# A change to a kernel

A Trainium2 kernel in raw Bass. Each change is traced through the code before it is run; then its result is given, and at the end why.

## The inputs

From the reference program:

~~~python
D_MODEL = 1024
BATCH = 1
SEQ = 1024
DEPTH = 1
DEC_BATCH = 8
DEC_SEQ = 1
PAST_LEN = 4096
PAGE_SIZE = 128
MLA_HEADS = 8
Q_LORA = 384
KV_LORA = 256
QK_NOPE = 64
QK_ROPE = 32
V_HEAD = 64
Q_BLOCK = 128
RET_HEADS = 4
RET_DK = 128
RET_DV = 256
RET_CHUNK = 128
PEER_HEADS = 8
N_KEYS = 128
N_EXPERTS = N_KEYS * N_KEYS
PEER_DQ = 256
PEER_TOPK = 16
PEER_BLOCK = 128
ROPE_BASE = 10000.0
EPS = 1e-6
IN_WIDTH = Q_LORA + KV_LORA + QK_ROPE + 2 * RET_HEADS * RET_DK + 2 * RET_HEADS * RET_DV + 2 * D_MODEL
kernel_name = 'hybrid_mla_retention_peer_step'
_drawn_inputs = setup_inputs
def setup_inputs(seed: int = 0) -> dict:
    key = jax.random.key(seed)
    ks = jax.random.split(key, 24)
    f32 = jnp.float32
    n_pages = PAST_LEN // PAGE_SIZE
    n_phys = (DEC_BATCH * n_pages * 5) // 4
    def nrm(k, shape, scale):
        return jax.random.normal(k, shape, f32) * scale
    def gain(k, shape):
        return 1.0 + 0.02 * jax.random.normal(k, shape, f32)
    page_table = jax.random.permutation(ks[5], n_phys)[: DEC_BATCH * n_pages].reshape(DEC_BATCH, n_pages).astype(jnp.int32)
    return {
        'x_prompt': nrm(ks[0], (BATCH, SEQ, D_MODEL), 1.0),
        'x_sample': nrm(ks[1], (DEC_BATCH, DEC_SEQ, D_MODEL), 1.0),
        'cache_ckv': nrm(ks[2], (DEPTH, n_phys, PAGE_SIZE, KV_LORA), 1.0),
        'cache_krope': nrm(ks[3], (DEPTH, n_phys, PAGE_SIZE, QK_ROPE), 1.0),
        'state_ret': nrm(ks[4], (DEPTH, DEC_BATCH, RET_HEADS, RET_DK, RET_DV), RET_DK ** -0.5),
        'page_table': page_table,
        'attn_norm_g': gain(ks[6], (DEPTH, D_MODEL)),
        'w_in': nrm(ks[7], (DEPTH, D_MODEL, IN_WIDTH), D_MODEL ** -0.5),
        'q_norm_g': gain(ks[8], (DEPTH, Q_LORA)),
        'w_uq': nrm(ks[9], (DEPTH, Q_LORA, MLA_HEADS * (QK_NOPE + QK_ROPE)), Q_LORA ** -0.5),
        'kv_norm_g': gain(ks[10], (DEPTH, KV_LORA)),
        'w_uk': nrm(ks[11], (DEPTH, KV_LORA, MLA_HEADS, QK_NOPE), KV_LORA ** -0.5),
        'w_uv': nrm(ks[12], (DEPTH, KV_LORA, MLA_HEADS, V_HEAD), KV_LORA ** -0.5),
        'ret_norm_g': gain(ks[13], (DEPTH, RET_HEADS * RET_DV)),
        'w_oa': nrm(ks[14], (DEPTH, MLA_HEADS * V_HEAD, D_MODEL), (MLA_HEADS * V_HEAD) ** -0.5),
        'w_ob': nrm(ks[15], (DEPTH, RET_HEADS * RET_DV, D_MODEL), (RET_HEADS * RET_DV) ** -0.5),
        'w_out': nrm(ks[16], (DEPTH, D_MODEL, D_MODEL), D_MODEL ** -0.5),
        'ffn_norm_g': gain(ks[17], (DEPTH, D_MODEL)),
        'peer_w_q': nrm(ks[18], (DEPTH, D_MODEL, PEER_HEADS * PEER_DQ), D_MODEL ** -0.5),
        'peer_sub_keys': nrm(ks[19], (DEPTH, 2, PEER_HEADS, N_KEYS, PEER_DQ // 2), (PEER_DQ // 2) ** -0.5),
        'peer_u': nrm(ks[20], (DEPTH, N_EXPERTS, D_MODEL), D_MODEL ** -0.5),
        'peer_v': nrm(ks[21], (DEPTH, N_EXPERTS, D_MODEL), PEER_HEADS ** -0.5),
        'final_norm_g': gain(ks[22], (D_MODEL,)),
    }
def setup_inputs(seed=0):
    import zlib
    import numpy as np
    out = dict(_drawn_inputs(seed))
    spreads = {}
    factors = {'cache_krope': 2.79,
     'q_norm_g': 8.0,
     'kv_norm_g': 2.738,
     'ret_norm_g': 10.425,
     'final_norm_g': 7.679,
     'ffn_norm_g': 4.343}
    for name, (base, spread) in spreads.items():
        noise = np.random.default_rng([zlib.crc32(name.encode()), seed]).standard_normal(out[name].shape)
        drawn = base * np.exp(spread * noise) if base else spread * noise
        out[name] = __import__('jax').numpy.asarray(drawn.astype(out[name].dtype))
    for name, factor in factors.items():
        out[name] = (out[name] * factor).astype(out[name].dtype)
    return out
~~~

## The kernel

This version passes the check below. Parts that the changes do not touch are left out, as marked.

~~~python
from contextlib import ExitStack
import numpy as np
import concourse.bass as bass
from concourse import mybir
ALU = mybir.AluOpType
ACT = mybir.ActivationFunctionType
F32 = mybir.dt.float32
I32 = mybir.dt.int32
U32 = mybir.dt.uint32
AX = mybir.AxisListType.X
ds = bass.ds
P = 128
EPS = 1e-6
ROPE_BASE = 10000.0
TOPK = 16
NEG = -1e30
# ... lines 17 to 21 left out
        self.sem, self.per = sem, per
    def wait(self, eng, t, k=None):
        value = t * self.per + (self.per if k is None else k)
        if isinstance(value, int) and value <= 0:
            return
        eng.wait_ge(self.sem, value)
class Link:
    def __init__(self, sem):
        self.sem, self.k = sem, 0
# ... lines 31 to 34 left out
    def mark(self, ins):
        ins.then_inc(self.sem, 1)
        self.k += 1
# ... lines 38 to 40 left out
    def __init__(self, filled, drained, order, banks, blocks, before=None):
        self.filled, self.drained, self.banks, self.before, self.blocks = filled, drained, banks, before, blocks
# ... lines 43 to 49 left out
    def bank(self, t, name, i=0):
# ... lines 51 to 60 left out
    def wait_drained(self, eng, t, name, i=0):
        if t >= 0:
            eng.wait_ge(self.drained, self.at[t, name][i] + 1)
def program(nc, a, out, const):
    _, SEQ, D = a["x_prompt"].shape
    NB = a["x_sample"].shape[0]
    _, NPHYS, PAGE, KVL = a["cache_ckv"].shape
    ROPE = a["cache_krope"].shape[3]
    _, _, RH, RDK, RDV = a["state_ret"].shape
    NPAGES = a["page_table"].shape[1]
# ... lines 71 to 74 left out
    _, _, PH, NK, PD = a["peer_sub_keys"].shape
    assert PAGE == P and NK == P and PD == P and RDK == P and D == 1024 and NB == 8
    HD = NOPE + ROPE
    T = SEQ // P
    KC = D // P
    QC = QL // P
    SCALE = float(HD) ** -0.5
# ... lines 82 to 113 left out
    with ExitStack() as ctx:
        def sb(name, words, dt=F32):
            return ctx.enter_context(nc.sbuf_tensor(name, [P, words], dt))
        def sem(name):
            return ctx.enter_context(nc.semaphore(name))
        def signal(name, per=1):
            return Signal(sem(name), per)
        def grid(ap, n):
            return ap.rearrange("p (a b) -> p a b", a=n)
        ident = sb("ident", P)
# ... lines 124 to 140 left out
        KV = sb("KV", max(NH * SEQ, NPAGES * KVL) + max(T * NH * VH, NPAGES * ROPE + 3072))
        VAT = max(NH * SEQ, NPAGES * KVL)
# ... lines 143 to 147 left out
        px = sb("px", D)
# ... lines 149 to 151 left out
        pg = [sb(f"pg{i}", P) for i in range(2)]
# ... lines 153 to 157 left out
        WK = sb("WK", max(4 * D, NPAGES * P) + 8)
# ... lines 159 to 187 left out
        i0, i1 = sb("i0", P), sb("i1", P)
        gs = sb("gs", 2 * PH)
# ... lines 190 to 207 left out
        p_owner = decay_t[0:NB, 0:P]
        p_rank = decay_t[0:TOPK, P:2 * P]
        p_sel = decay_t[:, 2 * P:2 * P + NB + TOPK]
        p_tmp = decay_t[:, 3 * P:4 * P]
        p_idf, p_wt, p_dots, p_ga, p_gb, p_coef = (q_decay[:, i * PH:(i + 1) * PH] for i in range(6))
        p_selc = q_decay[:, P:P + PH * NB]
        p_id = pe_id[T % 2][:, 0:PH]
        p_x = t2
        p_u = [rows[:, i * D:(i + 1) * D] for i in range(4)] + [WK[:, i * D:(i + 1) * D] for i in range(4)]
        p_v = [KV[:, i * D:(i + 1) * D] for i in range(7)] + [xt[:, :]]
        PS = ctx.enter_context(nc.psum_tensor("PS", [P, 8 * 512], F32))
        bank = [PS[:, i * 512:(i + 1) * 512] for i in range(8)]
# ... lines 220 to 245 left out
        A = Jobs(sem("act_filled"), sem("act_drained"), a_order, bank[0:3], blocks)
# ... lines 247 to 253 left out
        AS = Jobs(sem("s_act_filled"), sem("s_act_drained"), [(0, n, c) for n, c in s_names], bank[0:2], blocks, A)
        DS = Jobs(sem("s_dve_filled"), sem("s_dve_drained"), [(0, "out", 2), (0, "pscore", 4)], [PS[:, 4 * 512:6 * 512]],
# ... lines 256 to 274 left out
        x2_normed = signal("x2_normed")
        q_rstd_in = signal("q_rstd_in")
# ... lines 277 to 282 stand in the diff
        pdl = Link(sem("expert_steps"))
        gate_pool, gate_dve, gate_pe, gate_sp = (sem(f"{e}_passed") for e in ("pool", "dve", "pe", "sp"))
        row_in = [sem(f"row_arrived{i}") for i in range(RING)]
        u_used = signal("u_used", P)
        v_pe_used = signal("v_pe_used")
        v_dve_used = signal("v_dve_used")
        NPAIR = PH * TOPK
        on_pe = []
        for n in range(T * NPAIR):
            turn = (n + LAG) % NPAIR // 2
            busy = n + LAG < (T - 1) * NPAIR and any(a <= turn < b for a, b in VECTOR_TURNS)
            last = (n + LAG - (T - 1) * NPAIR) // 2
# ... lines 295 to 298 left out
        pe_before = [sum(on_pe[:n]) for n in range(T * NPAIR + 1)]
        dve_before = [n - pe_before[n] for n in range(T * NPAIR + 1)]
        STEPS = T * NPAIR + LAG
        turns = []
        for s in range(STEPS):
            turns += [("u", s)] if s < T * NPAIR else []
# ... lines 305 to 312 left out
        def wait_row_free(eng, i):
# ... lines 314 to 318 left out
            elif on_pe[n]:
                eng.wait_ge(v_pe_used.sem, pe_before[n + 1])
            else:
                eng.wait_ge(v_dve_used.sem, dve_before[n + 1])
# ... lines 323 to 339 left out
        s_setup = sem("s_setup")
        s_flat = sem("s_flat")
# ... lines 342 to 348 stand in the diff
        s_max = signal("s_max")
        s_mrow = signal("s_mrow")
# ... lines 351 to 364 left out
        p_built = sem("p_built")
        p_spread = sem("p_spread")
# ... lines 367 to 373 stand in the diff
        p_summed = sem("p_summed")
        block = ctx.enter_context(nc.Block())
# ... lines 376 to 386 left out
        def sp_rope(sp, t):
            q_roped.wait(sp, t - 1)
            sp.dma_start(ropeb[:, :], const["rope"][ds(t * P, P), :]).then_inc(rope_in.sem, 16)
        def sp_residual(sp, t):
# ... lines 391 to 393 left out
            else:
                sp.dma_start(xr[t % 2][:, :], a["x_prompt"][0][ds(t * P, P), :]).then_inc(xr_in.sem, 16)
        def sp_front(sp, t, sample=False):
            if not sample:
                committed.wait(sp, t - 1)
# ... lines 399 to 420 left out
        def sp_store_y(sp, t, n=P):
            y_ready.wait(sp, t)
            dst = (out["y_p"][0][ds(t * P, P), :] if n == P else out["y_s"].rearrange("b s d -> (b s) d"))
            sp.dma_start(dst, xr[t % 2][0:n, :]).then_inc(y_stored, 16)
# ... lines 425 to 428 left out
        turned = [KV[:, VAT + PAGE_SLOTS * P + i * 1152:VAT + PAGE_SLOTS * P + (i + 1) * 1152] for i in range(2)]
        def scores_at(b):
            return 4 * 512 if b % 2 == 0 else 0
        def krope_at(g):
            i = g % PAGE_SLOTS
            return KV[:, VAT + i * 4 * ROPE:VAT + (i + 1) * 4 * ROPE]
        def s_state_buf(b):
            at_ = VAT + NPAGES * ROPE + b % 3 * RH * RDV
            return KV[:, at_:at_ + RH * RDV]
        def sp_sample(sp):
            pv_done.wait(sp, T - 1)
            def load_state(b):
                sp.dma_start(s_state_buf(b).rearrange("p (h e) -> p h e", h=RH),
                             a["state_ret"][0][ds(b, 1)].rearrange("o h d e -> d (o h) e")).then_inc(s_state_in[b % 3], 16)
            def load_pages(g):
                _, numbers = nc.values_load_multi_w_load_instructions(
                    pages_reg[0:1, 4 * g:4 * g + 4], engines=[mybir.EngineType.SP], min_val=0, max_val=NPHYS - 1)
                if g >= PAGE_SLOTS:
                    sp.wait_ge(s_pv.sem, g - PAGE_SLOTS + 1)
                for k, page in enumerate(numbers):
                    sp.dma_start(page_at(g)[:, k * KVL:(k + 1) * KVL],
                                 a["cache_ckv"][0][ds(page, 1)].rearrange("o p c -> (o p) c")).then_inc(s_pages[g % PAGE_SLOTS], 16)
# ... lines 451 to 457 stand in the diff
                if b + 2 < NB:
                    s_oret.wait(sp, b - 1)
# ... lines 460 to 479 left out
        def _(sp):
            n = 0
            for dst, src in ((ident[:, :], const["ident"]), (decay_t[:, :], const["decay"]), (q_decay[:, :], const["q_decay"]),
# ... lines 483 to 490 left out
                sp.dma_start(dst, src).then_inc(const_in, 16)
                n += 16
            with nc.allow_non_contiguous_dma("gains are read once, one value per partition"):
                for dst, src in ((attn_gain_t, a["attn_norm_g"]), (q_gain_t, a["q_norm_g"]), (ret_gain_t, a["ret_norm_g"])):
                    sp.dma_start(dst[:, :], src[0].rearrange("(k p) -> p k", p=P)).then_inc(const_in, 16)
# ... lines 496 to 517 left out
        def pool_gathers(pool):
            for i, (kind, n) in enumerate(turns):
                t, m = divmod(n, NPAIR)
                if kind == "u" and m == 0:
                    chosen.wait(pool, t)
                wait_row_free(pool, i)
                pool.indirect_dma_start(row_slot(kind, n), None, a["peer_u" if kind == "u" else "peer_v"][0],
                                        bass.IndirectOffsetOnAxis(ap=pe_id[t % 2][:, m:m + 1], axis=0)
                                        ).then_inc(row_in[i % RING], 16)
        @block.gpsimd
        def _(pool):
            nc.gpsimd.memset(state[:, :], 0.0).then_inc(zeroed, 1)
# ... lines 530 to 539 stand in the diff
                return min(pairs, (i + 1) * pairs // FRONT_YIELDS)
            done = 0
            for turns, share in shares:
# ... lines 543 to 546 left out
        def beside(front, experts, pairs, shares=None):
            names, done = [], 0
            for i, at_ in enumerate(front):
                upto = dealt(i, pairs, shares)
                names.append((at_, upto - done))
# ... lines 552 to 603 left out
        def pe_front(pe, t, sample=False):
# ... lines 605 to 721 left out
            def turned_queries(i):
                J.wait_drained(pe, tj, "wq", i)
                transposes(J, tj, pe, "pqT", i, [z[:, (4 * i + k) * P:(4 * i + k + 1) * P] for k in range(4)])
            def key_scores(i):
                DD.may_fill(pe, tj, "pscore", i)
                J.wait_drained(pe, tj, "pqT", i)
# ... lines 728 to 730 left out
                        last = nc.tensor.matmul(DD.bank(tj, "pscore", i)[:, (2 * c + k) * P:(2 * c + k + 1) * P],
                                                WK[:, q * P:(q + 1) * P], keys_t[:, g * P:(g + 1) * P], start=True, stop=True)
# ... lines 733 to 749 left out
        def pe_sample(pe):
# ... lines 751 to 755 left out
            last.then_inc(AS.filled, 1)
# ... lines 757 to 761 left out
            nc.tensor.transpose(AS.bank(0, "qrT")[0:ROPE, NH * NB:(NH + 1) * NB], knat[0:NB, NOPE:HD],
                                ident[0:NB, 0:NB]).then_inc(AS.filled, 1)
# ... lines 764 to 783 left out
            for i in range(4):
# ... lines 785 to 789 left out
                last.then_inc(AS.filled, 1)
            AS.wait_drained(pe, 0, "ukT", 3)
# ... lines 792 to 796 left out
            last.then_inc(AS.filled, 1)
            AS.wait_drained(pe, 0, "qabs")
            pe.wait_ge(s_ret_sum, 1)
        def pe_sample_attention(pe):
            def score(b, c):
# ... lines 802 to 806 left out
                at_ = scores_at(b) + c * P
# ... lines 808 to 824 left out
            def maxima(b):
                s_max.wait(pe, b)
                nc.tensor.transpose(bank[6][0:1, 256:256 + P], mx[:, 0:1], ident[:, :]).then_inc(s_mrow.sem, 1)
            def max_column(b):
                s_rowm.wait(pe, b)
                nc.tensor.matmul(bank[6][:, 384:385], rowm4, ident[0:1, 0:1], start=True, stop=True).then_inc(s_mcol.sem, 1)
            def totals(b):
                s_exp.wait(pe, b)
                nc.tensor.matmul(bank[6][:, 392:393], sel4, sums[:, 0:1], start=True, stop=False)
                nc.tensor.matmul(bank[6][:, 392:393], pnew4, ident[0:1, 0:1], start=False, stop=True).then_inc(s_l_filled.sem, 1)
# ... lines 835 to 872 left out
        def pe_experts(pe):
            for step in range(STEPS):
                n = step - LAG
                if n >= 0 and on_pe[n]:
                    first = n - n % NPAIR
                    start, stop = pe_before[n] == pe_before[first], pe_before[n + 1] == pe_before[first + NPAIR]
                    diag_ready.wait(pe, 0, pe_before[n + 1])
                    wait_row(pe, "v", n)
                    if start:
                        sums_read.wait(pe, n // NPAIR - 1)
# ... lines 883 to 885 left out
                    last.then_inc(v_pe_used.sem, 1)
# ... lines 887 to 889 left out
        def _(pe):
# ... lines 891 to 898 left out
            experts = pe_experts(pe)
            beside(pe_front(pe, 0), experts, 0)
# ... lines 901 to 921 stand in the diff
            if load_at[t, name, i][1] == 4:
                yield name
# ... lines 924 to 930 left out
        def act_copy(dst, scale=1.0):
            return lambda b: nc.scalar.activation(dst, b, ACT.Copy, scale=scale)
        def act_gained(act, J, tj, name, i, dst, gain, count=4):
            J.wait_filled(act, tj, name, i)
            b = J.bank(tj, name, i)
            for k in range(count):
                g = count * i + k
                last = nc.scalar.activation(dst[:, g * P:(g + 1) * P], b[:, k * P:(k + 1) * P], ACT.Copy,
                                            scale=gain[:, g:g + 1])
            last.then_inc(J.drained, 1)
        def act_x_load(act, t):
            A.wait_drained(act, t - 1, "wq", 3)
# ... lines 943 to 945 left out
            else:
                act.dma_start(xload, a["x_prompt"][0][ds(t * P, P), :]).then_inc(x_in.sem, 16)
# ... lines 948 to 956 left out
        def act_branch(act, J, t, tj):
            for i in range(2):
# ... lines 959 to 962 left out
                nc.scalar.activation(z[:, D + i * BW:D + (i + 1) * BW], b[:, 0:BW], ACT.Copy).then_inc(J.drained, 1)
# ... lines 964 to 969 left out
        def act_front(act, t, sample=False):
# ... lines 971 to 975 left out
            act_drain(act, J, tj, "ckT", 0, lambda b: nc.scalar.activation(t2[:, 3 * P:5 * P], b[:, 0:2 * P], ACT.Copy))
# ... lines 977 to 982 left out
            for i in range(NU):
                if i == 1:
                    act_drain(act, J, tj, "rqT", 0, lambda b: nc.scalar.activation(rqt, b, ACT.Copy))
                    if not sample:
                        act_drain(act, J, tj, "rkT", 0, lambda b: nc.scalar.activation(rkt, b, ACT.Copy, scale=float(RDK) ** -0.5))
# ... lines 988 to 997 left out
            def normed():
                ret_rstd.wait(act, t)
                for h in range(RH):
                    nc.scalar.activation(oret[:, h * RDV:(h + 1) * RDV], oret[:, h * RDV:(h + 1) * RDV], ACT.Identity,
                                         bias=rstat[:, RH + h:RH + h + 1],
                                         scale=rstat[:, 3 * RH + h:3 * RH + h + 1]).then_inc(ret_normed.sem, 1)
# ... lines 1004 to 1012 left out
            else:
# ... lines 1014 to 1028 left out
                for i in range(2):
                    act_drain(act, J, tj, "qT", i, lambda b: nc.scalar.activation(qt[0:HD, 4 * i * P:4 * (i + 1) * P], b[0:HD, :], ACT.Copy))
# ... lines 1031 to 1048 left out
            act_drain(act, J, tj, "ovT", 0, lambda b: nc.scalar.activation(t2[:, 0:512], b, ACT.Copy))
# ... lines 1050 to 1055 left out
            for i in range(2):
                act_drain(act, J, tj, "mT", i, lambda b: nc.scalar.activation(t2[:, 4 * i * P:4 * (i + 1) * P], b, ACT.Copy, scale=0.5))
# ... lines 1058 to 1060 left out
            for i in range(2):
                act_drain(act, J, tj, "x2T", i, lambda b: nc.scalar.activation(xt[:, 4 * i * P:4 * (i + 1) * P], b, ACT.Copy))
            yield "x2"
            DD = DS if sample else DJ
            def turned(i):
                act_drain(act, J, tj, "pqT", i, lambda b: nc.scalar.activation(WK[:, 4 * i * P:4 * (i + 1) * P], b, ACT.Copy))
            def scored(i):
                act_drain(act, DD, tj, "pscore", i, lambda b: nc.scalar.activation(
                    wide.rearrange("p (c g k) -> p c g k", c=2, g=PH)[:, :, 2 * i:2 * i + 2],
                    b[:, 0:4 * P].rearrange("p (c g k) -> p c g k", c=2, g=2), ACT.Copy))
            for i in range(4):
                if i > 0:
                    turned(i - 1)
                yield "wq"
                act.wait_ge(w_used, used_through(t, "wq", i))
                b = J.bank(tj, "wq", i)
                if i >= 2:
                    J.wait_drained(act, tj, "wq", i - 2)
# ... lines 1079 to 1081 left out
                nc.scalar.activation(z[:, i * BW:(i + 1) * BW], b[:, 0:BW], ACT.Copy).then_inc(J.drained, 1)
                if i > 0:
                    scored(i - 1)
                yield "wq"
            if not sample:
                act_x_load(act, t + 1)
            turned(3)
            yield "pqT"
            scored(3)
            yield "top"
# ... lines 1092 to 1098 stand in the diff
            yield "end"
        junk = WK[:, 3 * D:4 * D]
        def act_sample(act):
            act_drain(act, AS, 0, "qnT", 0, lambda b: nc.scalar.activation(psq[0:NOPE, 0:NH * NB], b[0:NOPE, 0:NH * NB], ACT.Copy))
            AS.wait_filled(act, 0, "qrT")
            nc.scalar.activation(nkr[0:ROPE, :], AS.bank(0, "qrT")[0:ROPE, NH * NB:(NH + 1) * NB], ACT.Copy)
            for j in range(4):
                last = nc.scalar.activation(qr4[32 * j:32 * (j + 1), :], AS.bank(0, "qrT")[0:ROPE, 0:NH * NB], ACT.Copy)
            last.then_inc(AS.drained, 1)
# ... lines 1108 to 1111 left out
            for i in range(4):
                act_drain(act, AS, 0, "ukT", i, lambda b: nc.scalar.activation(ukt[0:NOPE, 4 * i * P:4 * (i + 1) * P], b[0:NOPE, :], ACT.Copy))
            AS.wait_filled(act, 0, "qabs")
            nc.scalar.activation(qabs[:, :], AS.bank(0, "qabs")[:, 0:2 * NH * NB], ACT.Copy)
# ... lines 1116 to 1120 left out
            last.then_inc(AS.drained, 1)
# ... lines 1122 to 1128 left out
        def act_sample_attention(act):
            AS.wait_drained(act, 0, "qabs")
            act.wait_ge(s_setup, 1)
            def stage_queries(b):
                s_sc_filled.wait(act, b - 2)
                nc.scalar.activation(qsc[b % 2].rearrange("p (k m) -> p k m", k=9)[:, :, 0:NH],
                                     qrep.rearrange("p (k h b) -> p k h b", k=9, h=NH)[:, :, :, b], ACT.Copy).then_inc(s_staged.sem, 1)
            def exponents(b):
                s_nm.wait(act, b)
                s_pt.wait(act, b - 1)
                nc.scalar.activation(WK[:, 0:D], PS[:, scores_at(b):scores_at(b) + 2 * 512], ACT.Exp, bias=nmx[:, 0:1], scale=SCALE,
                                     accum_out=sums[:, 0:1]).then_inc(s_exp.sem, 1)
                s_diff.wait(act, b)
                nc.scalar.activation(pnew4.rearrange("p (j m) -> p j m", j=4), drow.unsqueeze(1).broadcast_to([1, 4, 32]), ACT.Exp,
                                     scale=SCALE).then_inc(s_exp.sem, 1)
            def scaled(b):
                s_pv_new.wait(act, b)
                s_weight.wait(act, b)
                nc.scalar.activation(o_sc, bank[6][:, 0:KVL], ACT.Copy, scale=sums[:, 1:2]).then_inc(s_osc.sem, 1)
            def turned_out(b):
                s_ot_filled.wait(act, b)
                nc.scalar.activation(ota.rearrange("p (c b) -> p c b", b=NB)[:, :, b], bank[6][:, 400:400 + 2 * NH],
                                     ACT.Copy).then_inc(s_ota.sem, 1)
            def load_ropes(g):
                if g >= NB * NCH:
                    return
                _, numbers = nc.values_load_multi_w_load_instructions(
                    pages_reg[0:1, 4 * g:4 * g + 4], engines=[mybir.EngineType.Activation], min_val=0, max_val=NPHYS - 1)
# ... lines 1157 to 1163 stand in the diff
            for b in range(NB):
                for c in range(NCH):
# ... lines 1166 to 1170 left out
                    yield "page"
            for stage in (exponents, scaled, turned_out):
                stage(NB - 1)
        V = nc.vector
# ... lines 1175 to 1182 left out
        def spread(ap, n, width):
            return ap.unsqueeze(2).broadcast_to([P, n, width])
# ... lines 1185 to 1218 left out
        def dve_front(dve, t, sample=False):
# ... lines 1220 to 1249 left out
            if not sample:
                V.tensor_tensor(kd.rearrange("p (h d) -> p h d", h=RH), rqk[:, RH * P:].rearrange("p (h d) -> p h d", h=RH),
                                spread(k_decay[:, :], RH, P), ALU.mult).then_inc(k_decayed.sem, 1)
# ... lines 1253 to 1275 left out
            else:
# ... lines 1277 to 1289 left out
                for h in range(RH):
                    hs = slice(h * RDV, (h + 1) * RDV)
                    ins = V.scalar_tensor_tensor(out=state[:, hs], in0=state[:, hs], scalar=const["chunk_decay"][h],
# ... lines 1293 to 1307 left out
            if not sample:
                for h in range(NH):
# ... lines 1310 to 1315 left out
                    V.tensor_tensor_reduce(out=sc[h % 2][:, 0:w], in0=DD.bank(tj, "score", h)[:, 0:w], in1=maskb[:, 0:w],
                                           scale=1.0, scalar=NEG * 2, op0=ALU.add, op1=ALU.max,
# ... lines 1318 to 1353 left out
            link(dve, V.tensor_tensor_reduce(out=WK[:, 0:D], in0=xin[:, :], in1=xin[:, :], scale=1.0, scalar=0.0, op0=ALU.mult,
# ... lines 1355 to 1360 left out
            def choose(i, part):
                groups = [c * PH + 2 * i + k for c in range(2) for k in range(2)]
                if part == 0:
                    DD.wait_drained(dve, tj, "pscore", i)
# ... lines 1365 to 1370 stand in the diff
                for part in range(2):
                    choose(i, part)
                    yield "wq"
            J.wait_drained(dve, tj, "wq", 3)
# ... lines 1375 to 1377 left out
            yield "pqT"
            choose(2, 1)
            yield "top"
            if not sample:
# ... lines 1382 to 1388 left out
            for i in range(2):
                half = sv[:, i * PH * TOPK:(i + 1) * PH * TOPK].rearrange("p (h k) -> p h k", h=PH)
                link.mark(V.tensor_tensor(half, half, spread(r[:, i:2 * PH:2], PH, TOPK), ALU.mult))
# ... lines 1392 to 1406 left out
            gw, eid = pg[t % 2], pe_id[t % 2]
# ... lines 1408 to 1415 left out
            link.mark(V.tensor_copy(dif3[:, :, 0:1], sif3[0][:, :, 0:1]))
            link.mark(V.tensor_tensor(dif3[:, :, 1:TOPK], sif3[0][:, :, 1:TOPK], sif3[0][:, :, 0:TOPK - 1], ALU.subtract))
            link(dve, V.tensor_copy(tf[:, :], tp[:, :]))
            for which, (op, edges, table, dst) in enumerate(((ALU.is_ge, starts16, dif3, i0), (ALU.is_equal, iota16, sif3[1], i1))):
                if which == 1:
                    link.mark(V.tensor_scalar(i1[:, :], tf[:, :], float(CORNER[1][3]), 2.0, ALU.is_ge, ALU.mult))
# ... lines 1422 to 1428 left out
                link(dve, V.tensor_tensor(oh.rearrange("p (s a) -> p s a", s=P), spread(tf[:, :], P, TOPK),
                                          over(edges[:, :], P, TOPK), op))
                yield "linA"
                link(dve, V.tensor_tensor(oh4, oh4, table.unsqueeze(2).broadcast_to([P, PH, TOPK, TOPK]), ALU.mult))
# ... lines 1433 to 1444 stand in the diff
            A.wait_filled(dve, t, "probT", prob_groups(t) * (h + 1) - 1)
        def dve_sample_ret(dve):
            AS.wait_drained(dve, 0, "rqT")
            AS.wait_drained(dve, 0, "qrT")
            dve.wait_ge(s_zero, 2)
            link = fd
            for i in range(2):
                link.mark(V.memset(qsc[i], 0.0))
            link.mark(V.memset(snew, 0.0))
            link(dve, V.tensor_reduce(sel4[:, 0:32], ident[:, :].rearrange("p (j m) -> p m j", j=4), AX, ALU.add))
            V.tensor_copy(sel4[:, 32:P].rearrange("p (j m) -> p j m", j=3),
                          sel4[:, 0:32].unsqueeze(1).broadcast_to([P, 3, 32])).then_inc(s_setup, 1)
            def mask(b):
# ... lines 1458 to 1461 left out
                V.tensor_tensor(qmb[b % 2].rearrange("p (h b) -> p h b", h=RH),
                                rqt.rearrange("p (h c) -> p h c", h=RH)[:, :, 0:NB],
                                diag8[:, b * NB:(b + 1) * NB].unsqueeze(1).broadcast_to([P, RH, NB]), ALU.mult).then_inc(s_masked.sem, 1)
            mask(0)
            for b in range(NB):
# ... lines 1467 to 1470 left out
                for h in range(RH):
                    hs = slice(h * RDV, (h + 1) * RDV)
                    last = V.scalar_tensor_tensor(out=s_state_buf(b)[:, hs], in0=s_state_buf(b)[:, hs], scalar=const["gamma"][h],
                                                  in1=PS[:, 4 * 512 + h * RDV:4 * 512 + (h + 1) * RDV], op0=ALU.mult, op1=ALU.add)
                last.then_inc(s_state_new.sem, 1)
                yield "ret"
        def dve_sample(dve):
            link = fd
# ... lines 1479 to 1486 stand in the diff
            def half_max(b, i):
                s_sc_filled.wait(dve, b, 4 * (i + 1))
                at_ = scores_at(b) + i * 512
                link.mark(V.tensor_reduce(nr[:, i:i + 1], PS[:, at_:at_ + 512], AX, ALU.max))
# ... lines 1491 to 1494 left out
            def row_maxima(b):
                s_mrow.wait(dve, b)
                link(dve, V.tensor_reduce(rowm, bank[6][0:1, 256:256 + P].rearrange("p (j m) -> p m j", j=4), AX, ALU.max))
                V.tensor_tensor(rowm4.rearrange("p (j m) -> p j m", j=4), rowm.unsqueeze(1).broadcast_to([1, 4, 32]),
                                snew.unsqueeze(1).broadcast_to([1, 4, 32]), ALU.max).then_inc(s_rowm.sem, 1)
# ... lines 1500 to 1532 left out
        def dve_experts(dve):
            link = pdl
            for step in range(STEPS):
                if step < T * NPAIR:
                    g, k = divmod(step, TOPK)
                    wait_row(dve, "u", step)
                    row, at_ = row_slot("u", step), g % 2 * TOPK + k
                    V.tensor_tensor_reduce(out=row, in0=row, in1=px[:, :], scale=1.0, scalar=0.0, op0=ALU.mult,
                                           op1=ALU.add, accum_out=dots[:, at_:at_ + 1]).then_inc(u_used.sem, 1)
# ... lines 1542 to 1546 left out
                        V.tensor_tensor(ga_[:, :], ga_[:, :], d, ALU.mult).then_inc(gelu_in.sem, 1)
                if step % TOPK == 1 and TOPK < step <= T * NPAIR + 1:
                    g = step // TOPK - 1
# ... lines 1550 to 1555 stand in the diff
                    V.scalar_tensor_tensor(out=c, in0=ga_[:, :], scalar=0.5, in1=pg[t % 2][:, h * TOPK:(h + 1) * TOPK],
                                           op0=ALU.mult, op1=ALU.mult).then_inc(coefs_ready.sem, 1)
                n = step - LAG
                if n >= 0 and not on_pe[n]:
                    g, k = divmod(n, TOPK)
                    y = xr[g // PH % 2]
                    coefs_ready.wait(dve, 0, g + 1)
                    wait_row(dve, "v", n)
# ... lines 1564 to 1571 stand in the diff
                    yield "rows"
        def dve_finish(dve, t):
            y = xr[t % 2]
            v_dve_used.wait(dve, 0, dve_before[(t + 1) * NPAIR])
            v_pe_used.wait(dve, 0, pe_before[(t + 1) * NPAIR])
            for c in range(2):
                h = slice(c * 512, (c + 1) * 512)
                pdl.mark(V.tensor_tensor(y[:, h], y[:, h], bank[3 + 4 * c], ALU.add))
            pdl.join(dve)
            for c in range(2):
                h = slice(c * 512, (c + 1) * 512)
                V.tensor_tensor_reduce(out=bank[3 + 4 * c], in0=y[:, h], in1=y[:, h], scale=1.0, scalar=0.0, op0=ALU.mult,
                                       op1=ALU.add, accum_out=fin[:, c:c + 1]).then_inc(sums_read.sem, 1)
            sums_read.wait(dve, t)
            dve_final_norm(dve, pdl, y, P)
# ... lines 1587 to 1605 stand in the diff
                link.mark(V.tensor_tensor_reduce(out=p_u[h], in0=p_u[h], in1=p_x[:, :], scale=1.0, scalar=0.0, op0=ALU.mult,
                                                 op1=ALU.add, accum_out=p_dots[:, h:h + 1]))
# ... lines 1608 to 1612 left out
            link(dve, V.scalar_tensor_tensor(out=p_coef, in0=p_gb, scalar=1.0, in1=p_dots, op0=ALU.add, op1=ALU.mult))
            link(dve, V.scalar_tensor_tensor(out=p_coef, in0=p_coef, scalar=0.5, in1=p_wt, op0=ALU.mult, op1=ALU.mult))
# ... lines 1615 to 1624 stand in the diff
        def dve_final_norm(dve, link, y, n):
            link(dve, V.tensor_tensor(fin[0:n, 0:1], fin[0:n, 0:1], fin[0:n, 1:2], ALU.add))
# ... lines 1627 to 1630 left out
        def dve_commit(dve, t):
            x2_normed.wait(dve, t)
            u_used.wait(dve, t - 1)
            V.tensor_copy(px[:, :], xn2).then_inc(committed.sem, 1)
            committed.wait(dve, t)
        def act_experts(act):
            for step in range(STEPS):
                if step % TOPK == 0 and TOPK <= step <= T * NPAIR:
                    g = step // TOPK - 1
                    gelu_in.wait(act, 0, g + 1)
                    nc.scalar.activation(gb_[:, :], ga_[:, :], ACT.Tanh, scale=GELU_C).then_inc(gelu_tanh.sem, 1)
                n = step - LAG + 1
                if 0 <= n < T * NPAIR and on_pe[n]:
                    g, k = divmod(n, TOPK)
                    coefs_ready.wait(act, 0, g + 1)
                    if pe_before[n + 1] > DIAGS:
                        act.wait_ge(v_pe_used.sem, pe_before[n + 1] - DIAGS)
                    nc.scalar.activation(diag(n), ident[:, :], ACT.Copy, scale=gcoef[:, g % 2 * TOPK + k:g % 2 * TOPK + k + 1]
# ... lines 1649 to 1652 left out
        def _(act):
            act.wait_ge(const_in, 16 * CONST_LOADS)
            for i in range(4):
                KJ.wait_filled(act, 0, "keys", i)
                nc.scalar.activation(keys_t[:, 4 * i * P:4 * (i + 1) * P], KJ.bank(0, "keys", i), ACT.Copy).then_inc(KJ.drained, 1)
            for _ in act_linA(act, 0):
                pass
            experts = act_experts(act)
            beside(act_front(act, 0), experts, 0)
# ... lines 1662 to 1669 stand in the diff
        def _(dve):
            dve.wait_ge(const_in, 16 * CONST_LOADS)
# ... lines 1672 to 1681 left out
            for t in range(1, T):
                beside(dve_front(dve, t), experts, NPAIR // 2)
                dve_commit(dve, t)
            V.memset(oret, 0.0).then_inc(s_zero, 1)
            beside(dve_front(dve, T, sample=True), experts, (NPAIR + LAG) // 2, SAMPLE_SHARES)
# ... lines 1687 to 1694 left out
PAGE_SLOTS = 14
# ... lines 1696 to 1729 left out
def kernel(**inputs):
# ... lines 1731 to 1742 left out
    _, _, page, kvl = inputs["cache_ckv"].shape
# ... lines 1744 to 1753 left out
    out = {n: nc.dram_tensor(f"out_{n}_dram", s, _mybir.dt.from_np(_np.dtype("float32")), kind="ExternalOutput").ap()
           for n, s in outs.items()}
# ... lines 1756 to 1758 left out
~~~

## The check

Each version is built for the chip and then run in the instruction-level simulator with its race detector on. The run must end, and the outputs must be finite and agree with the reference within bounds. A version can fail by a data race, a semaphore race, a deadlock, NaN or inf, wrong values, a read of memory that it has not written, or a refusal by the build. The simulator fills memory that was never written with NaN and refuses most reads of bytes that still belong to an earlier tile. The race detector takes semaphore waits and drains, with what follows from them, as order. Queue order serves between TensorE's matmuls and transposes, except in the row-tile case below; on another engine it does not order a compute instruction's write after an earlier compute instruction's read, whatever the distance. It also counts as data races, when nothing orders them, two engines on one PSUM bank and 32-partition quadrant, reads included; two matmuls from different row tiles of one tiling mode into one bank and quadrant; and two Pool instructions in which different Q7 cores both read or both write the same 16 partitions, the cores being counted from each operand's start partition. A wait on an engine's compute instruction covers its earlier compute instructions. Most reads of SBUF or PSUM bytes last written under another tensor's name are refused, padding included.

## Change 1, to the kernel above

~~~diff
--- before.py
+++ after.py
@@ -277,6 +277,7 @@
         top_shifted = signal("top_shifted")
         top_exp = signal("top_exp")
         chosen = signal("chosen")
+        weighted = signal("weighted")
         committed = signal("committed")
         ckv_stored = sem("ckv_stored")
         fd = Link(sem("front_steps"))
@@ -342,7 +343,6 @@
         s_staged = signal("s_staged")
         NCH = NPAGES // 4
         s_pages = [sem(f"s_pages{i}") for i in range(PAGE_SLOTS)]
-        s_kropes = [sem(f"s_kropes{i}") for i in range(PAGE_SLOTS)]
         s_new_filled = signal("s_new_filled")
         s_turned = signal("s_turned", NCH)
         s_sc_filled = signal("s_sc_filled", NCH)
@@ -367,7 +367,7 @@
         p_ids = sem("p_ids")
         p_rows_out = sem("p_rows_out")
         p_u_in = [sem(f"p_u_arrived{h}") for h in range(PH)]
-        p_v_in = sem("p_v_arrived")
+        p_v_in = [sem(f"p_v_arrived{h}") for h in range(PH)]
         p_gelu_in = sem("p_gelu_in")
         p_tanh = sem("p_tanh")
         p_coefs = sem("p_coefs")
@@ -451,7 +451,7 @@
                 if g < NCH:
                     for k, page in enumerate(numbers):
                         sp.dma_start(krope_at(g)[:, k * ROPE:(k + 1) * ROPE],
-                                     a["cache_krope"][0][ds(page, 1)].rearrange("o p c -> (o p) c")).then_inc(s_kropes[g % PAGE_SLOTS], 16)
+                                     a["cache_krope"][0][ds(page, 1)].rearrange("o p c -> (o p) c")).then_inc(s_pages[g % PAGE_SLOTS], 16)
             for b in range(2):
                 load_state(b)
             for b in range(NB):
@@ -530,10 +530,13 @@
             pool.wait_ge(keys_read, 1)
             pool_gathers(pool)
             pool.wait_ge(p_ids, 1)
-            for table, places in ((a["peer_u"][0], p_u), (a["peer_v"][0], p_v)):
+            committed.wait(pool, T)
+            v_pe_used.wait(pool, 0, pe_before[T * NPAIR])
+            v_dve_used.wait(pool, 0, dve_before[T * NPAIR])
+            for table, places, arrived in ((a["peer_u"][0], p_u, p_u_in), (a["peer_v"][0], p_v, p_v_in)):
                 for h in range(PH):
                     pool.indirect_dma_start(places[h], None, table, bass.IndirectOffsetOnAxis(ap=p_id[:, h:h + 1], axis=0)
-                                            ).then_inc(p_u_in[h] if places is p_u else p_v_in, 16)
+                                            ).then_inc(arrived[h], 16)
         checkpoints = []
         def dealt(i, pairs, shares):
             if shares is None:
@@ -901,21 +904,25 @@
             for t in range(1, T):
                 beside(pe_front(pe, t), experts, NPAIR // 2)
             beside(pe_front(pe, T, sample=True), experts, (NPAIR + LAG) // 2, SAMPLE_SHARES)
+            AS.wait_drained(pe, 0, "wq", 3)
+            AS.wait_drained(pe, 0, "pqT", 3)
+            DS.wait_drained(pe, 0, "pscore", 3)
+            pe.wait_ge(p_built, 2)
+            nc.tensor.transpose(bank[0][:, 0:NB], p_owner, ident[0:NB, 0:NB])
+            nc.tensor.transpose(bank[0][:, NB:NB + TOPK], p_rank, ident[0:TOPK, 0:TOPK])
+            chosen.wait(pe, T)
+            nc.tensor.matmul(bank[0][:, P:2 * P], p_owner, i0[0:NB, :], start=True, stop=True).then_inc(p_spread, 1)
             committed.wait(pe, T)
-            pe.wait_ge(p_built, 2)
-            nc.tensor.transpose(bank[3][:, 0:NB], p_owner, ident[0:NB, 0:NB])
-            nc.tensor.transpose(bank[3][:, NB:NB + TOPK], p_rank, ident[0:TOPK, 0:TOPK])
-            nc.tensor.matmul(bank[3][:, P:2 * P], p_owner, i0[0:NB, :], start=True, stop=True)
-            nc.tensor.matmul(bank[3][:, 2 * P:3 * P], p_owner, pg[T % 2][0:NB, :], start=True, stop=True)
             for c in range(2):
-                last = nc.tensor.matmul(bank[6 + c], p_owner, px[0:NB, c * 512:(c + 1) * 512], start=True, stop=True)
+                last = nc.tensor.matmul(bank[1 + c], p_owner, px[0:NB, c * 512:(c + 1) * 512], start=True, stop=True)
             last.then_inc(p_spread, 1)
+            weighted.wait(pe, T)
+            nc.tensor.matmul(bank[6][:, 0:P], p_owner, pg[T % 2][0:NB, :], start=True, stop=True).then_inc(p_spread, 1)
             pe.wait_ge(p_coefs, 1)
-            pe.wait_ge(p_rows_out, 1)
-            pe.wait_ge(p_v_in, 16 * PH)
             for h in range(PH):
+                pe.wait_ge(p_v_in[h], 16)
                 for c in range(2):
-                    last = nc.tensor.matmul(bank[6 + c][0:NB, :], p_selc[:, h * NB:(h + 1) * NB], p_v[h][:, c * 512:(c + 1) * 512],
+                    last = nc.tensor.matmul(bank[4 + c][0:NB, :], p_selc[:, h * NB:(h + 1) * NB], p_v[h][:, c * 512:(c + 1) * 512],
                                             start=(h == 0), stop=(h == PH - 1))
             last.then_inc(p_summed, 1)
         def act_block(act, J, t, tj, name, i, emit):
@@ -1092,7 +1099,7 @@
             yield "top"
             gw = pg[t % 2]
             for i, at_ in enumerate(LIN_A_YIELDS if sample else act_linA(act, t + 1)):
-                if i == 11:
+                if i == 9:
                     top_shifted.wait(act, t)
                     nc.scalar.activation(gw[:, :], gw[:, :], ACT.Exp).then_inc(top_exp.sem, 1)
                 yield at_
@@ -1157,7 +1164,7 @@
                 s_turned.wait(act, 0, g - PAGE_SLOTS + 1)
                 for k, page in enumerate(numbers):
                     act.dma_start(krope_at(g)[:, k * ROPE:(k + 1) * ROPE],
-                                  a["cache_krope"][0][ds(page, 1)].rearrange("o p c -> (o p) c")).then_inc(s_kropes[g % PAGE_SLOTS], 16)
+                                  a["cache_krope"][0][ds(page, 1)].rearrange("o p c -> (o p) c")).then_inc(s_pages[g % PAGE_SLOTS], 16)
             for i in range(3):
                 act.wait_ge(s_state_stored[i], 16 * len(range(i, NB, 3)))
             stage_queries(0)
@@ -1365,6 +1372,11 @@
                 for f in ("max", "index") if part == 0 else ("replace", "second", "second index"):
                     top_step(link, f, wide, P, sv, si, groups)
                     link.join(dve)
+            if sample:
+                V.tensor_copy(p_owner.rearrange("p (b k) -> p b k", b=NB),
+                              ident[0:NB, 0:NB].unsqueeze(2).broadcast_to([NB, NB, TOPK])).then_inc(p_built, 1)
+                V.tensor_copy(p_rank.rearrange("p (b k) -> p b k", b=NB),
+                              ident[0:TOPK, 0:TOPK].unsqueeze(1).broadcast_to([TOPK, NB, TOPK])).then_inc(p_built, 1)
             for i in range(4):
                 yield "wq"
             for i in range(2):
@@ -1433,12 +1445,12 @@
                 yield "linA"
                 link(dve, V.tensor_reduce(dst[:, :], oh.rearrange("p (s a) -> p s a", s=P), AX, ALU.add))
             link(dve, V.scalar_tensor_tensor(out=i0[:, :], in0=i0[:, :], scalar=float(NK), in1=i1[:, :], op0=ALU.mult, op1=ALU.add))
-            link.mark(V.tensor_copy(eid[:, :], i0[:, :]))
+            V.tensor_copy(eid[:, :], i0[:, :]).then_inc(chosen.sem, 1)
             top_exp.wait(dve, t)
             link(dve, V.tensor_reduce(gs[:, 0:PH], gw[:, :].rearrange("p (h k) -> p h k", h=PH), AX, ALU.add))
             link(dve, V.reciprocal(gs[:, PH:2 * PH], gs[:, 0:PH]))
             V.tensor_tensor(gw[:, :].rearrange("p (h k) -> p h k", h=PH), gw[:, :].rearrange("p (h k) -> p h k", h=PH),
-                            spread(gs[:, PH:2 * PH], PH, TOPK), ALU.mult).then_inc(chosen.sem, 1)
+                            spread(gs[:, PH:2 * PH], PH, TOPK), ALU.mult).then_inc(weighted.sem, 1)
             yield "linA"
             yield "end"
         def A_job_read(dve, t, h):
@@ -1479,8 +1491,7 @@
             def turn(g):
                 if g >= NB * NCH:
                     return
-                dve.wait_ge(s_pages[g % PAGE_SLOTS], 4 * 16 * (g // PAGE_SLOTS + 1))
-                dve.wait_ge(s_kropes[g % PAGE_SLOTS], 4 * 16 * (g // PAGE_SLOTS + 1))
+                dve.wait_ge(s_pages[g % PAGE_SLOTS], 8 * 16 * (g // PAGE_SLOTS + 1))
                 s_sc_filled.wait(dve, 0, g - 1)
                 V.transpose(turned[g % 2][:, 0:4 * KVL], page_at(g))
                 V.transpose(turned[g % 2][:, 4 * KVL:4 * KVL + P], krope_at(g)).then_inc(s_turned.sem, 1)
@@ -1550,6 +1561,7 @@
                     t, h = divmod(g, PH)
                     d, c = (x[:, g % 2 * TOPK:(g % 2 + 1) * TOPK] for x in (dots, gcoef))
                     gelu_tanh.wait(dve, 0, g + 1)
+                    weighted.wait(dve, t)
                     link(dve, V.scalar_tensor_tensor(out=ga_[:, :], in0=gb_[:, :], scalar=1.0, in1=d, op0=ALU.add, op1=ALU.mult))
                     diag_ready.wait(dve, 0, pe_before[max(g - 1, 0) * TOPK])
                     v_dve_used.wait(dve, 0, dve_before[max(g - 1, 0) * TOPK])
@@ -1564,8 +1576,6 @@
                     v_dve_used.wait(dve, 0, dve_before[n])
                     V.scalar_tensor_tensor(out=y[:, :], in0=row_slot("v", n), scalar=gcoef[:, g % 2 * TOPK + k:g % 2 * TOPK + k + 1],
                                            in1=y[:, :], op0=ALU.mult, op1=ALU.add).then_inc(v_dve_used.sem, 1)
-                if n >= 0 and n % NPAIR == NPAIR - 1 and n + 1 == T * NPAIR:
-                    dve_finish(dve, n // NPAIR)
                 if n >= NPAIR and n % NPAIR == 0:
                     dve_finish(dve, n // NPAIR - 1)
                 if step % 2:
@@ -1587,19 +1597,18 @@
         def dve_experts_sample(dve):
             link = pdl
             y = xr[T % 2]
-            V.tensor_copy(p_owner.rearrange("p (b k) -> p b k", b=NB),
-                          ident[0:NB, 0:NB].unsqueeze(2).broadcast_to([NB, NB, TOPK])).then_inc(p_built, 1)
-            V.tensor_copy(p_rank.rearrange("p (b k) -> p b k", b=NB),
-                          ident[0:TOPK, 0:TOPK].unsqueeze(1).broadcast_to([TOPK, NB, TOPK])).then_inc(p_built, 1)
-            dve.wait_ge(p_spread, 1)
-            link(dve, V.tensor_copy(p_sel, bank[3][:, 0:NB + TOPK]))
-            for at_, dst in ((P, p_idf), (2 * P, p_wt)):
+            def ranked(spread_out, dst):
                 link(dve, V.tensor_tensor(p_tmp.rearrange("p (h k) -> p h k", h=PH),
-                                          bank[3][:, at_:at_ + P].rearrange("p (h k) -> p h k", h=PH),
+                                          spread_out.rearrange("p (h k) -> p h k", h=PH),
                                           over(p_sel[:, NB:NB + TOPK], PH, TOPK), ALU.mult))
                 link(dve, V.tensor_reduce(dst, p_tmp.rearrange("p (h k) -> p h k", h=PH), AX, ALU.add))
-                if dst is p_idf:
-                    V.tensor_copy(p_id, p_idf).then_inc(p_ids, 1)
+            dve.wait_ge(p_spread, 1)
+            link(dve, V.tensor_copy(p_sel, bank[0][:, 0:NB + TOPK]))
+            ranked(bank[0][:, P:2 * P], p_idf)
+            V.tensor_copy(p_id, p_idf).then_inc(p_ids, 1)
+            dve.wait_ge(p_spread, 3)
+            ranked(bank[6][:, 0:P], p_wt)
+            dve_finish(dve, T - 1)
             dve.wait_ge(p_rows_out, 1)
             for h in range(PH):
                 dve.wait_ge(p_u_in[h], 16)
@@ -1615,10 +1624,10 @@
             V.tensor_tensor(p_selc.rearrange("p (h b) -> p h b", h=PH), over(p_sel[:, 0:NB], PH, NB),
                             spread(p_coef, PH, NB), ALU.mult).then_inc(p_coefs, 1)
             dve.wait_ge(p_summed, 1)
-            link(dve, V.tensor_tensor(y[0:NB, :], y[0:NB, :], PS[0:NB, 6 * 512:8 * 512], ALU.add))
+            link(dve, V.tensor_tensor(y[0:NB, :], y[0:NB, :], PS[0:NB, 4 * 512:6 * 512], ALU.add))
             for c in range(2):
                 h = slice(c * 512, (c + 1) * 512)
-                link.mark(V.tensor_tensor_reduce(out=bank[6 + c][0:NB, :], in0=y[0:NB, h], in1=y[0:NB, h], scale=1.0, scalar=0.0,
+                link.mark(V.tensor_tensor_reduce(out=bank[4 + c][0:NB, :], in0=y[0:NB, h], in1=y[0:NB, h], scale=1.0, scalar=0.0,
                                                  op0=ALU.mult, op1=ALU.add, accum_out=fin[0:NB, c:c + 1]))
             link.join(dve)
             dve_final_norm(dve, link, y, NB)
@@ -1662,8 +1671,8 @@
             for t in range(1, T):
                 beside(act_front(act, t), experts, NPAIR // 2)
             beside(act_front(act, T, sample=True), experts, (NPAIR + LAG) // 2, SAMPLE_SHARES)
-            act.wait_ge(p_spread, 1)
-            nc.scalar.activation(p_x[:, :], PS[:, 6 * 512:8 * 512], ACT.Copy).then_inc(p_rows_out, 1)
+            act.wait_ge(p_spread, 2)
+            nc.scalar.activation(p_x[:, :], PS[:, 512:3 * 512], ACT.Copy).then_inc(p_rows_out, 1)
             act.wait_ge(p_gelu_in, 1)
             nc.scalar.activation(p_gb, p_ga, ACT.Tanh, scale=GELU_C).then_inc(p_tanh, 1)
         @block.vector
~~~

### Trace

1. The diff, hunk by hunk.
   - A new signal `weighted`.
   - `s_kropes` goes and `p_v_in` becomes eight semaphores.
   - SP's rope loads for g < NCH now increment `s_pages`.
   - Pool gains waits on `committed`, `v_pe_used` and `v_dve_used`, and its gathers use one semaphore per h.
   - The PE tail moves to banks 0, 1-2, 6 and 4-5, with `p_spread` reaching 3. It gains waits on AS and DS drains, and loses the `p_rows_out` wait.
   - ACT's exp moves from i == 11 to i == 9.
   - ACT's rope loads increment `s_pages`.
   - `p_owner` and `p_rank` are built in the sample front.
   - `chosen` sits on the `eid` copy and `weighted` on the `gw` product.
   - `turn` waits once.
   - The expert coefficients wait for `weighted`.
   - `dve_finish(T-1)` moves into the sample tail, where `ranked` appears.
   - The final sum reads banks 4-5, and ACT copies banks 1-2 after `p_spread` 2.

2. Shared `s_pages`. NCH = 32/4 = 8, slots = 14, groups = 64. For g = 0, SP issues 4 page and 4 rope loads: 8*16 = 128, and `turn(0)` waits for 128. For g = 10 the ropes come from ACT and the pages from SP, again 128. For g = 14 (slot 0) the wait is 256. For g = 63, 63//14 = 4 gives 640.

3. Can an increment of the next round stand in for a missing one? Pages of g = 14 are issued after `s_pv.sem` >= 1, so after the value product of group 0, which follows its scores and so its turn. Ropes of g = 14 are issued after `s_turned` >= 1. Both lie behind the DVE wait for 128. The Trainium skill's DMA page warns that in-flight transfers on one semaphore can fill each other's count. Here every wait is for the full total of everything issued on that slot, so no subset satisfies it. Two issuing queues do not change that sum.

4. `chosen` on `V.tensor_copy(eid[:, :], i0[:, :])`. The `i0` write just before is inside `link(dve, ...)`, which waits, so the copy reads a finished `i0`. Pool reads `pe_id` after `chosen`, which fires at completion of the copy. The removed `link.mark` lowers both the count and `k`, so later joins stay matched.

5. Does anybody read `gw` too early now that `chosen` no longer covers it? The printed readers are the coefficient op and the PE matmul with `pg[T % 2]`. The first has `weighted.wait(dve, t)`: for g = 0, t = 0, value 1; for g = 63, t = 7, value 8. Front t precedes the experts of block t in DVE's stream, so this self-wait ends. The second has `weighted.wait(pe, T)`, value 9, and front T gives the ninth. Both are covered.

6. ACT's exp at i == 9. It waits `top_shifted`, and DVE later waits `top_exp`. A cycle would need DVE to want something ACT emits after its ninth linA step before DVE signals `top_shifted`. The place of that signal is in lines left out; the printed `yield "linA"` steps of DVE follow the top work. `LIN_A_YIELDS` had to be longer than 11 before, so index 9 exists. No cycle shows.

7. Early `p_owner`/`p_rank`. They overwrite `decay_t[0:8, 0:128]` and `decay_t[0:16, 128:256]`. Are old decay reads finished? The masks serve prompt chunks, fronts up to T-1. `choose` ends each step in `link.join(dve)`, and a wait on an engine's compute instruction covers its earlier compute instructions. Reads by other engines are not printed. The new lines stand at the level of `dve_front`, outside `choose` and under `if sample:`, so they run once and `p_built` reaches 2.

8. PE into bank 0. AS owns banks 0-1, and its last jobs are wq and pqT. PE waits for wq 3 and pqT 3 drained, both ACT copies, and these cover ACT's earlier reads of bank 0 or 1 as well. Bank 2's ACT readers lie before those drains. The transposes and the matmul all start at partition 0 with K = 8 or 16, so no two different row tiles meet. No accumulation is open in bank 0, so `start=True` clears nothing needed.

9. Bank 6 for the weights: `turned_out` on ACT and `row_maxima` on DVE read it last, both long before the AS drains and `weighted`. Banks 4-5 for the final sum: `DS.wait_drained(pe, 0, "pscore", 3)` closes ACT's copies, and attention scores there came earlier. Expert sums stay in banks 3 and 7, which the new tail never writes on PE.

10. `p_spread` values: 1 after the id spread, 2 after banks 1-2, 3 after bank 6, all in PE order. DVE waits 1 and reads bank 0 only, while PE writes 1, 2 and 6. ACT waits 2 and reads `PS[:, 512:3*512]`, exactly banks 1 and 2. DVE waits 3 and reads bank 6. No engine pair shares a bank. PE's `px` read follows `committed.wait(pe, T)`, and the same wait orders ACT's write of `t2` after DVE's earlier use.

11. Dropped `p_rows_out` on PE: the final matmuls write banks 4-5 while ACT's copy reads 1-2, so that wait is unnecessary. DVE still waits for `p_rows_out` before reading `p_x`.

12. Pool's gathers. `p_ids` now precedes PE's px spread. The targets are `rows`, WK, KV[0:7168] and `xt`. The row slots are covered by `committed` T (which follows `u_used`) and the two v counters. PE last read WK and `xt` in its key scores and wq products, before `p_spread` 1, which DVE awaited before `p_ids`. ACT writes of WK are covered by the pqT drain PE waited for. KV below VAT = 8192 was last used in attention, earlier in all streams. `p_id` lies in `pe_id[0]`; block 7's gathers read `pe_id[1]`.

13. `ranked`. Both ops are linked, so the second call's write of `p_tmp` follows the first call's reduce. `p_id` is copied from a finished `p_idf`. Each `tensor_tensor` has one PSUM input, legal for VectorE.

14. `dve_finish(T-1)` moved. It waits all v counts, adds banks 3 and 7 into `xr[1]`, and uses `fin`; the sample uses `xr[0]`. Does anyone block on its `y_ready` before it? SP's printed `sp_store_y` waits it; the place is left out, but the old call already stood at the end of the experts. DVE's waits before it are `p_spread` 1 and 3, which depend on PE, `chosen`, `committed` and `weighted`, none on SP's store. Its final-norm operands lie in none of the gathers' targets, so the gathers do not overwrite them. Order of `y_ready` stays T-1, then T.

15. `p_v_in[h]` gets one gather each, 16, and PE waits it before the matmul of that h. Semaphores: +1, -14, +7, a net fall.

16. Weighing. The riskiest new access is PE's early write of bank 0 and the slot-shared `s_pages` count; the first is closed by `AS.wait_drained(pe, 0, "wq", 3)` with `"pqT", 3`, the second by the full total `8 * 16 * (g // PAGE_SLOTS + 1)`. Remaining doubt rests on left-out readers of `decay_t` and the place of `top_shifted`. The forecast is a pass.

Verdict before the run: it passes the check (chance of passing: 80 in 100).

### Result

The version passed the check. It also gave the right result on a Trainium2 chip.

## Why change 1 passed

A near version failed with a data race:

~~~text
PsumBankConflict: PSUM bank conflict (core 0): DVE READ(PS) and the earlier PE WRITE(PS) both use PSUM bank 0, partitions 0-31, and nothing orders them: the earlier instruction is PE instruction #7212 and engine DVE is only synchronized with PE instructions through #7209.
Prior Instruction I-24347 :  PE Matmult wait:S[weighted]>=9 out=[dt.float32@PS_set+256:[[4096, 128], [1, 128]]] in=[dt.float32@pg0_set:[[128, 8], [1, 128]], dt.float32@decay_t_set:[[512, 8], [1, 128]]] start_tensor_calc=True stop_tensor_calc=True tile_size=(32, 128) tile_position=(0, 0)  update:S[p_spread]++1
[cut]
~~~

From that version to this one:

~~~diff
--- before.py
+++ after.py
@@ -918,5 +918,5 @@
             last.then_inc(p_spread, 1)
             weighted.wait(pe, T)
-            nc.tensor.matmul(bank[0][:, 2 * P:3 * P], p_owner, pg[T % 2][0:NB, :], start=True, stop=True).then_inc(p_spread, 1)
+            nc.tensor.matmul(bank[6][:, 0:P], p_owner, pg[T % 2][0:NB, :], start=True, stop=True).then_inc(p_spread, 1)
             pe.wait_ge(p_coefs, 1)
             for h in range(PH):
@@ -1598,15 +1598,15 @@
             link = pdl
             y = xr[T % 2]
-            def ranked(at_, dst):
+            def ranked(spread_out, dst):
                 link(dve, V.tensor_tensor(p_tmp.rearrange("p (h k) -> p h k", h=PH),
-                                          bank[0][:, at_:at_ + P].rearrange("p (h k) -> p h k", h=PH),
+                                          spread_out.rearrange("p (h k) -> p h k", h=PH),
                                           over(p_sel[:, NB:NB + TOPK], PH, TOPK), ALU.mult))
                 link(dve, V.tensor_reduce(dst, p_tmp.rearrange("p (h k) -> p h k", h=PH), AX, ALU.add))
             dve.wait_ge(p_spread, 1)
             link(dve, V.tensor_copy(p_sel, bank[0][:, 0:NB + TOPK]))
-            ranked(P, p_idf)
+            ranked(bank[0][:, P:2 * P], p_idf)
             V.tensor_copy(p_id, p_idf).then_inc(p_ids, 1)
             dve.wait_ge(p_spread, 3)
-            ranked(2 * P, p_wt)
+            ranked(bank[6][:, 0:P], p_wt)
             dve_finish(dve, T - 1)
             dve.wait_ge(p_rows_out, 1)
~~~

The easiest place to break is PE's weight spread. It waits only for `weighted`, so it can run while DVE is still working from `dve.wait_ge(p_spread, 1)`: the copy into `p_sel` and the first `ranked` both read bank 0. Nothing makes PE wait for those reads.

This version writes the spread to `bank[6][:, 0:P]`, and DVE reads bank 6 only after `dve.wait_ge(p_spread, 3)`. The `px` spread, also free to run during those reads, goes to banks 1 and 2.

The near version wrote columns 256 to 383 of bank 0. The message names PE #7212, the matmul on `pg0` that waits for `weighted` 9, with DVE synchronised only through #7209. Three PE instructions follow #7209, up to and including #7212: two `px` matmuls, then the weight matmul. So #7209 is likely the id spread that raises `p_spread` to 1. The DVE instruction is not named; likely it is the `p_sel` copy or the first `ranked` multiply.

Different columns do not help. The check's rule, repeated in the message, counts bank and 32-partition quadrant. The Trainium skill's PSUM page states the same hazard for the chip: different addresses in one bank and quadrant still collide. The near version on a chip: not run.

The trace in hindsight. Step 10 decided it: the reads after `p_spread` 1, 2 and 3 use bank 0, banks 1 and 2, and bank 6, apart from what PE may be writing. Step 9 looks at the earlier readers of bank 6, but its claim that `row_maxima` is the last on DVE is not supported: `totals` fills column 392 of that bank after it, for a reader that is left out.

Step 12 is false in "`p_ids` now precedes PE's px spread". `p_ids` follows `p_spread` 1, while the `px` spread waits for `committed`; neither waits for the other. Its conclusion does not need that order. Step 7 leans on the joins in `choose`, but the new lines stand before the last front's first call of `choose`, so that front's joins order no decay read before them; joins in earlier fronts, or other earlier waits, can.

Steps 6, 7, 8, 9, 12 and 14 rested partly on left-out lines: the place of `top_shifted`, readers of `decay_t`, use of banks 2 and 6, and earlier users of the gather buffers, SP's store. The simulator pass settles that no race or hang was met there in this build; the correct chip run is separate evidence for the values.

To carry over. When a PE spread is split so that DVE starts on the first part, check that each later matmul not held behind DVE's reads writes another PSUM bank (or quadrant), since separate columns of one bank do not keep them apart.
